# A change to a kernel

A Trainium2 kernel in Tile for eight cores. Each change is traced through the code before it is run; then its result is given, and at the end why.

## The inputs

From the reference program:

~~~python
D_MODEL = 2048
BATCH = 1
SEQ = 256
DEPTH = 1
MIX_WIDTH = D_MODEL
DA_WIDTH = MIX_WIDTH // 2
RW_WIDTH = MIX_WIDTH - DA_WIDTH
DA_HEADS = 8
DA_V_DIM = DA_WIDTH // DA_HEADS
DA_QK_DIM = DA_V_DIM // 2
RW_HEAD_SIZE = 64
RW_HEADS = RW_WIDTH // RW_HEAD_SIZE
RW_DECAY_LORA = 64
RW_A_LORA = 64
RW_GATE_LORA = 160
IN_COLS = 3 * DA_WIDTH + 3 * RW_WIDTH
Q_BLOCK = 128
N_GROUPS = 4
EXPERTS_PER_GROUP = 8
N_EXPERTS = N_GROUPS * EXPERTS_PER_GROUP
TOP_K_IN_GROUP = 2
D_EXPERT = 512
MOE_BLOCK = 128
NORM_EPS = 1e-6
LN_X_EPS = 64e-5
kernel_name = 'hybrid_diffattn_rwkv7_hmoe'
~~~

The reference program's inputs, by name, type and shape, before any split over the cores:

~~~text
x: bfloat16 [1, 256, 2048]
g_mix: bfloat16 [1, 2048]
w_in: bfloat16 [1, 2048, 6144]
w_out: bfloat16 [1, 2048, 2048]
da_lambda_q1: bfloat16 [1, 64]
da_lambda_k1: bfloat16 [1, 64]
da_lambda_q2: bfloat16 [1, 64]
da_lambda_k2: bfloat16 [1, 64]
da_subln_g: bfloat16 [1, 128]
rw_mu_x: bfloat16 [1, 3, 2048]
rw_mu_rkv: bfloat16 [1, 3, 1024]
rw_w0: bfloat16 [1, 1024]
rw_w1: bfloat16 [1, 2048, 64]
rw_w2: bfloat16 [1, 64, 1024]
rw_a0: bfloat16 [1, 1024]
rw_a1: bfloat16 [1, 2048, 64]
rw_a2: bfloat16 [1, 64, 1024]
rw_g1: bfloat16 [1, 2048, 160]
rw_g2: bfloat16 [1, 160, 1024]
rw_k_k: bfloat16 [1, 1024]
rw_k_a: bfloat16 [1, 1024]
rw_r_k: bfloat16 [1, 16, 64]
rw_ln_w: bfloat16 [1, 1024]
rw_ln_b: bfloat16 [1, 1024]
g_ffn: bfloat16 [1, 2048]
moe_w_group: bfloat16 [1, 2048, 4]
moe_b_group: bfloat16 [1, 4]
moe_w_expert: bfloat16 [1, 2048, 32]
moe_b_expert: bfloat16 [1, 4, 8]
moe_w_gate: bfloat16 [1, 32, 2048, 512]
moe_w_up: bfloat16 [1, 32, 2048, 512]
moe_w_down: bfloat16 [1, 32, 512, 2048]
g_final: bfloat16 [2048]
~~~

## The kernel

This version passes the check below. Parts that the changes do not touch are left out, as marked.

~~~python
import math
import numpy as np
import ml_dtypes
from concourse import mybir
import concourse.bass as bass
from concourse.masks import make_identity
BF = mybir.dt.bfloat16
F32 = mybir.dt.float32
F32R = mybir.dt.float32r
ALU = mybir.AluOpType
ACT = mybir.ActivationFunctionType
AX = mybir.AxisListType
GROUP = [list(range(8))]
DEPSYNC = mybir.DependencyInfo(mybir.DependencyClass.Sync, mybir.DependencyReason.DATA)
LAM_INIT = 0.8 - 0.6 * math.exp(0.0)
CH = 64
def input_shard_spec():
    E = ("core_a", "core_b", "hbm")
    return {
        "w_out": (None, None, E),
        "rw_w1": (None, None, E), "rw_a1": (None, None, E), "rw_g1": (None, None, E),
        "rw_w2": (None, None, E), "rw_a2": (None, None, E), "rw_g2": (None, None, E),
# ... lines 23 to 29 left out
    }
def _consts():
    p = np.arange(128)[:, None]
    f = np.arange(128)[None, :]
# ... lines 34 to 41 left out
    for o, base in [(j, j) for j in range(8)] + [(32 + j, 8 + j) for j in range(8)] + [(64 + 10 * (j % 2) + j // 2, 16 + j) for j in range(20)]:
        c1[base, o] = 1
        c1[36 + base, o] = c1[72 + base, o] = -1
        c2[36 + base, o] = c2[72 + base, o] = 1
    cols += [c1, c2]
    cb = np.concatenate([c.astype(np.float32) for c in cols], axis=1).astype(ml_dtypes.bfloat16)
# ... lines 48 to 53 left out
def kernel(tc, ins, outs):
    nc = tc.nc
    V, S, P, T, D = nc.vector, nc.scalar, nc.gpsimd, nc.tensor, nc.sync
# ... lines 57 to 60 left out
    with tc.sbuf_pool(name="keep", bufs=1) as kp, tc.sbuf_pool(name="ring", bufs=4) as ring:
        pA_cm, pD_cm = tc.psum_pool(name="psA", bufs=6), tc.psum_pool(name="psD", bufs=2)
        pools = {"A": pA_cm.__enter__(), "D": pD_cm.__enter__()}
        wk_cm = tc.sbuf_pool(name="wk", bufs=1)
        wk = wk_cm.__enter__()
        def ps(shape=(128, 512), dt=F32, w="A"):
            n = int(np.prod(shape[1:]))
            full = pools[w].tile([128, 512 if dt == F32 else 1024], dt, tag="bank", name="bank")
            ap = full[0:shape[0], 0:n]
            if len(shape) == 3:
                ap = ap.rearrange("p (a b) -> p a b", a=shape[1])
            elif len(shape) == 4:
                ap = ap.rearrange("p (a b c) -> p a b c", a=shape[1], b=shape[2])
            return ap
        idb_t = kp.tile([128, 128], BF, name="idb_t")
        idf_t = kp.tile([128, 128], F32, name="idf_t")
        idb, idf = idb_t[:], idf_t[:]
        for t_ in (idb, idf):
            P.memset(t_, 0.0)
            make_identity(nc, t_, nomemset=True)
        mid_cm = tc.sbuf_pool(name="mid", bufs=1)
        ep = mid_cm.__enter__()
        K = 1024
        R2, R1 = 0, 28 * K
        xt = ep.tile([128, 2, 2048], BF, name="xt", offset=R1)
        for b in range(2):
            D.dma_start(out=xt[:, b], in_=ins["x"][0, b * 128:(b + 1) * 128, :])
        gm = wk.tile([128, 16], BF, name="gm")
        S.dma_start(out=gm[:], in_=ins["g_mix"][0].rearrange("(p k) -> p k", p=128))
        mux = wk.tile([128, 3, 16], BF, name="mux")
        S.dma_start(out=mux[:], in_=ins["rw_mu_x"][0].rearrange("m (p k) -> p m k", p=128))
        lr = ep.tile([128, 16 * 36], BF, name="lr", offset=R1 + 8 * K)
# ... lines 93 to 95 left out
        S.dma_start(out=l_w, in_=ins["rw_w1"][0].rearrange("(p k) c -> p k c", p=128))
        S.dma_start(out=l_a, in_=ins["rw_a1"][0].rearrange("(p k) c -> p k c", p=128))
        S.dma_start(out=l_g, in_=ins["rw_g1"][0].rearrange("(p k) c -> p k c", p=128))
        S.preload_act_table_set("natural_log_exp_and_others")
        win = {q: ep.tile([128, 16, 128], BF, name=f"win{q}", offset=(R1 + K * (22 + 4 * (q - 3)) if q > 2 else R2 + K * (16 + 4 * q))) for q in (3, 4, 5, 0, 1, 2)}
        def load_win(q):
            return D.dma_start(out=win[q][:], in_=ins["w_in"][0].rearrange("(p k) c -> p k c", p=128)[:, :, bass.ds(pid * 128 + 1024 * q, 128)])
        load_win(3)
        cb = kp.tile([128, cb_np.shape[1]], BF, name="cb")
# ... lines 105 to 107 left out
        pr = wk.tile([16, 128], BF, name="pr")
        P.memset(pr[:], 0.0)
        def load_pr():
            P.dma_start(out=pr[0:3, :], in_=ins["rw_mu_rkv"][0])
            for i, n in enumerate(("rw_w0", "rw_a0", "rw_k_k", "rw_k_a", "rw_ln_w", "rw_ln_b")):
                P.dma_start(out=pr[3 + i:4 + i, :], in_=ins[n][0:1, :])
            P.dma_start(out=pr[9:10, :], in_=ins["rw_r_k"][0].rearrange("h n -> (h n)").rearrange("(o n) -> o n", o=1))
        w2w = kp.tile([128, 128], BF, name="w2w")
        w2a = kp.tile([128, 128], BF, name="w2a")
        g2 = kp.tile([128, 2, 128], BF, name="g2")
# ... lines 118 to 123 left out
        load_win(0)
        m_su = cb[:, 0:128]
        m_si = cb[:, 128:256]
        m_lev = [cb[:, 384 + 128 * i:512 + 128 * i] for i in range(6)]
        m_rank = cb[:, 1152:1280]
        eps_t = kp.tile([128, 6], F32, name="eps_t")
        for i, v in enumerate((1e-6, 64e-5, 0.0, 1.0, -0.5)):
            V.memset(eps_t[:, i:i + 1], v)
        eps6, eps_ln, one_b, mhalf = eps_t[:, 0:1], eps_t[:, 1:2], eps_t[:, 3:4], eps_t[:, 4:5]
        ones_t = kp.tile([128, 128], F32, name="ones_t")
        V.memset(ones_t[:], 1.0)
        ones = ones_t[:]
        onesb_t = kp.tile([128, 128], BF, name="onesb_t")
        V.memset(onesb_t[:], 1.0)
        onesb = onesb_t[:]
        estk_t = wk.tile([128, 64], F32, name="estk_t")
        rst_t = wk.tile([128, 4, 64], F32, name="rst_t")
        V.memset(rst_t[:], 1.0)
        V.memset(rst_t[:, :, 0:1], 0.0)
        rst = rst_t[:].rearrange("p c s -> p (c s)")
        sc = wk.tile([128, 257], F32, name="sc")
        V.memset(sc[:, 0:1], 0.0)
        raws = [wk.tile([128, 257], F32, name=f"raw{i}") for i in range(3)]
        for t_ in raws:
            V.memset(t_[:, 0:1], 0.0)
        zwa = wk.tile([128, 256], F32, name="zwa")
        zg = wk.tile([128, 2, 256], F32, name="zg")
        V.memset(zg[:], 0.0)
        LW = ep.tile([128, 16, 128], BF, name="LW", offset=R1 + 18 * K)
        P.memset(LW[:, :, 108:128], 0.0)
        ltmp = ep.tile([128, 16, 36], F32, name="ltmp", offset=R1 + 9728)
# ... lines 155 to 157 left out
        P.tensor_copy(LW[:, :, 36:72], ltmp[:])
        P.tensor_tensor(LW[:, :, 72:108], ltmp[:], LW[:, :, 36:72], op=ALU.subtract)
        load_pr()
        AZ, RZ, BZ, KZ, VZ, YZ = (wk.tile([128, 4, 2, CH], F32, name=n) for n in ("AZ", "RZ", "BZ", "KZ", "VZ", "YZ"))
        qz = wk.tile([128, 2, 256], F32, name="qz")
        kd = wk.tile([128, 256], F32, name="kd")
        vt = wk.tile([128, 2, 128], F32, name="vt")
        cfx = wk.tile([128, 3, 128], F32, name="cfx")
        P.tensor_copy(cfx[:, 1:3].rearrange("p a f -> p (a f)"), cb[:, 1280:1536])
        P.tensor_copy(cfx[:, 0], cb[:, 256:384])
        blk1, c1, c2 = cfx[:, 0], cfx[:, 1], cfx[:, 2]
        w2wf, w2af, g2f = (wk.tile(sh, F32, name=n) for n, sh in (("w2wf", [128, 128]), ("w2af", [128, 128]), ("g2f", [128, 2, 128])))
        P.tensor_copy(w2wf[:], w2w[:])
        P.tensor_copy(w2af[:], w2a[:])
        P.tensor_copy(g2f[:], g2[:])
        ENG = mybir.EngineType
        ms = tc.manual_schedule(engines={ENG.PE, ENG.Activation, ENG.DVE})
        ms.__enter__()
        gmf = wk.tile([128, 16], F32, name="gmf")
        V.tensor_copy(gmf[:], gm[:])
        XT = ep.tile([128, 16, 2, 256], BF, name="XT", offset=R2)
        ssx = wk.tile([128, 2], F32, name="ssx")
        junk = ep.tile([128, 2048], BF, name="junk", offset=R1 + 14 * K)
        junk2 = ep.tile([128, 2048], BF, name="junk2", offset=R2 + 28 * K - 4 * K)
        pts = []
        def tr(k4):
            pt = ps((128, 4, 256), BF)
            for k in range(4):
                for b in range(2):
                    T.transpose(pt[:, k, b * 128:(b + 1) * 128], xt[:, b, k4 * 4 + k::16], idb)
            pts.append(pt)
        def hilo(ka):
            for k in range(4):
                for k4 in (ka, ka + 1):
                    kt = k4 * 4 + k
                    S.activation(XT[:, kt, 0, :], pts[k4][:, k, :], ACT.Copy, scale=gmf[:, kt:kt + 1])
                    V.scalar_tensor_tensor(XT[:, kt, 1, :], pts[k4][:, k, :], gmf[:, kt:kt + 1], XT[:, kt, 0, :], op0=ALU.mult, op1=ALU.subtract)
        def mm(pp, w, k0, k1):
            for kt in range(k0, k1):
                for hl in range(2):
                    T.matmul(pp, lhsT=w[:, kt, :], rhs=XT[:, kt, hl, :], start=(kt == 0 and hl == 0), stop=(kt == 15 and hl == 1))
        for k4 in range(4):
            tr(k4)
        hilo(0)
        S.activation(junk[:], xt[:, 0, :], ACT.Square, accum_out=ssx[:, 0:1])
        V.scalar_tensor_tensor(junk2[:], xt[:, 1, :], 1.0, xt[:, 1, :], op0=ALU.mult, op1=ALU.mult, accum_out=ssx[:, 1:2])
        hilo(2)
        ko = [0, 4, 1, 5, 2, 6, 3, 7, 8, 12, 9, 13, 10, 14, 11, 15]
        pr0 = ps((128, 256))
        pl = ps((128, 256))
        def mmo(pp, w, i0, i1):
            for i in range(i0, i1):
                kt = ko[i]
                for hl in range(2):
                    T.matmul(pp, lhsT=w[:, kt, :], rhs=XT[:, kt, hl, :], start=(i == 0 and hl == 0), stop=(i == 15 and hl == 1))
        mmo(pr0, win[3], 0, 12)
        mmo(pl, LW, 0, 12)
        mmo(pl, LW, 12, 16)
        mmo(pr0, win[3], 12, 16)
        lnx = wk.tile([128, 2], F32, name="lnx")
        rsx = wk.tile([128, 2], F32, name="rsx")
        S.activation(lnx[:], ssx[:], ACT.Ln, bias=eps6, scale=1.0 / 2048)
        S.activation(rsx[:], lnx[:], ACT.Exp, scale=-0.5)
        dg = wk.tile([128, 2, 128], F32, name="dg")
        for b in range(2):
            V.tensor_scalar(dg[:, b, :], idf, rsx[:, b:b + 1], None, op0=ALU.mult)
        V.tensor_tensor(estk_t[:], idf[:, 0:64], idf[:, 64:128], op=ALU.add)
        estk = estk_t[:]
        prb = ps((128, 256))
        T.matmul(prb, lhsT=ones, rhs=dg[:].rearrange("p b c -> p (b c)"), start=True, stop=True)
        rbc = kp.tile([128, 256], F32, name="rbc")
        S.copy(rbc[:], prb)
        ppt = ps((128, 16), BF)
        T.transpose(ppt, pr[:], idb[0:16, 0:16])
        prm = kp.tile([128, 16], F32, name="prm")
        V.tensor_copy(prm[:], ppt)
# ... lines 234 to 236 left out
        omka = kp.tile([128, 1], F32, name="omka")
# ... lines 238 to 241 left out
        T.matmul(pz, lhsT=c1, rhs=sc[:, 1:257], start=True, stop=False)
        T.matmul(pz, lhsT=c2, rhs=sc[:, 0:256], start=False, stop=True)
        mm(pp1, win[4], 0, 16)
        zl = wk.tile([128, 256], F32, name="zl")
        ze = wk.tile([128, 256], F32, name="ze")
        V.tensor_scalar(ze[:], pz, -40.0, None, op0=ALU.max)
        V.tensor_scalar(ze[0:32, :], ze[0:32, :], 2.0, None, op0=ALU.mult)
        S.activation(ze[:], ze[:], ACT.Exp, scale=-1.0)
        S.copy(zl[32:64, :], pz[32:64, :])
        S.activation(ze[:], ze[:], ACT.Ln, bias=one_b)
        S.activation(zl[0:32, :], ze[0:32, :], ACT.Exp, scale=-1.0)
        S.activation(zl[64:96, :], ze[64:96, :], ACT.Exp, scale=-1.0)
        zl_done = V.tensor_scalar(zl[0:32, :], zl[0:32, :], 2.0, -1.0, op0=ALU.mult, op1=ALU.add)
        with tc.collective(replica_groups=GROUP, shared_outs=[zwa[:], zg[:]], sems=1) as cc:
            (recv,) = cc.sems
            inc = 0
            for dst, src in ((zwa[0:64, :], zl[0:8, :]), (zwa[64:128, :], zl[32:40, :]),
                             (zg[0:80, 0, :], zl[64:74, :]), (zg[0:80, 1, :], zl[74:84, :])):
                inc += cc.remote_dma_broadcast_einops(dst, src, remote_sem=recv, repeat="R p f -> S (R p) f")
            cc.wait_inc(recv, inc, acquire=[zwa[:], zg[:]])
        for t_ in (BZ, KZ, VZ, AZ, RZ):
# ... lines 263 to 265 left out
        tc.add_manual_dep(load_win(1).ins, zl_done.ins.name, DEPSYNC, reason="the broadcast first")
        load_win(2)
        pr2 = wk.tile([4, 128], BF, name="pr2")
# ... lines 269 to 271 left out
        lamr = wk.tile([1, 4, 64], BF, name="lamr")
        for i, n in enumerate(("da_lambda_q1", "da_lambda_k1", "da_lambda_q2", "da_lambda_k2")):
            D.dma_start(out=lamr[:, i, :], in_=ins[n][0:1, :])
        alib = wk.tile([128, 256], F32, name="alib")
        D.dma_start(out=alib[:], in_=al_d[bass.ds(pid, 1)].rearrange("o p f -> (o p) f"))
        wo = kp.tile([128, 16, 256], BF, name="wo")
        D.dma_start(out=wo[:], in_=ins["w_out"][0].rearrange("(k p) c -> p k c", p=128))
        xs = kp.tile([128, 2, 256], BF, name="xs")
        D.dma_start(out=xs[:], in_=ins["x"][0].rearrange("(b p) c -> p b c", p=128)[:, :, bass.ds(pid * 256, 256)])
        wr = kp.tile([128, 2, 36], BF, name="wr")
        D.dma_start(out=wr[:, :, 0:4], in_=ins["moe_w_group"][0].rearrange("(a p) g -> p a g", p=128))
        D.dma_start(out=wr[:, :, 4:36], in_=ins["moe_w_expert"][0].rearrange("(a p) g -> p a g", p=128))
        grow = kp.tile([1, 512], BF, name="grow")
        D.dma_start(out=grow[:, 0:256], in_=ins["g_ffn"][0:1, :])
        D.dma_start(out=grow[:, 256:512], in_=ins["g_final"].rearrange("(o n) -> o n", o=1))
        brow = kp.tile([1, 36], BF, name="brow")
# ... lines 288 to 290 left out
        def load_piece(kind, e, pool):
            if kind == "d":
                w = pool.tile([128, 8192], BF, tag="w", name="w").rearrange("p (k c) -> p k c", k=4)
                src = ins["moe_w_down"][0, e].rearrange("(k p) c -> p k c", p=128)
                parts = [(w[:, q], src[:, q]) for q in range(4)]
            else:
                w = pool.tile([128, 8192], BF, tag="w", name="w").rearrange("p (k c) -> p k c", k=16)
                src = ins["moe_w_gate" if kind == "g" else "moe_w_up"][0, e].rearrange("(k p) c -> p k c", p=128)
                parts = [(w[:, 4 * q:4 * q + 4], src[:, 4 * q:4 * q + 4]) for q in range(4)]
            for o, i in parts:
                dm = D.dma_start(out=o, in_=i)
                if len(wdmas) >= 2:
                    tc.add_manual_dep(dm.ins, wdmas[-2].ins.name, DEPSYNC, reason="pace")
                wdmas.append(dm)
            return w
        wseq = {}
# ... lines 307 to 311 left out
        NRING = 4
        for o in order[:NRING]:
            wseq[o] = load_piece(*o, ring)
        def shifted(i, pp):
            raw = raws[i]
            V.tensor_tensor(raw[:, 1:257], pp, rbc[:], op=ALU.mult)
            df = wk.tile([128, 256], F32, name="df")
            V.tensor_tensor(df[:], raw[:, 0:256], raw[:, 1:257], op=ALU.subtract)
            o = wk.tile([128, 256], F32, name=f"rkv{i}")
            V.scalar_tensor_tensor(o[:], df[:], c_mu[i], raw[:, 1:257], op0=ALU.mult, op1=ALU.add)
            return o
        r_ = shifted(0, pr0)
        k_ = shifted(1, pp1)
        ms.__exit__(None, None, None)
        ms = tc.manual_schedule(engines={ENG.PE})
        ms.__enter__()
        pp2 = ps((128, 256))
        mm(pp2, win[5], 0, 3)
        wk0 = wk
        wk = ep
        moff = [R1]
        m2off = [R2]
        def wt(name, shape=(128, 256), dt=F32, at=None):
            nb = int(np.prod(shape[1:])) * (2 if dt == BF else 4)
            nb = (nb + 31) // 32 * 32
            o = moff[0] if at is None else at
            if at is None:
                moff[0] += nb
            return wk.tile(list(shape), dt, name=name, offset=o)
        def wt2(name, shape=(128, 256), dt=F32):
            nb = (int(np.prod(shape[1:])) * (2 if dt == BF else 4) + 31) // 32 * 32
            m2off[0] += nb
            return wk.tile(list(shape), dt, name=name, offset=m2off[0] - nb)
        da = {}
        def da_steps():
# ... lines 347 to 358 left out
            for b in range(2):
                for kt in range(16):
                    for hl in range(2):
                        T.matmul(pv[:, b], lhsT=XT[:, kt, hl, b * 128:(b + 1) * 128], rhs=win[2][:, kt, :], start=(kt == 0 and hl == 0), stop=(kt == 15 and hl == 1))
                    if kt % 4 == 3:
                        yield
            for b in range(2):
                V.tensor_scalar(vt[:, b], pv[:, b], rsx[:, b:b + 1], None, op0=ALU.mult)
            lam4 = wk0.tile([1, 2, 64], F32, name="lam4")
            V.tensor_tensor(lam4[:], lamr[:, 0::2, :], lamr[:, 1::2, :], op=ALU.mult)
            lams = wk0.tile([1, 2], F32, name="lams")
            V.tensor_reduce(lams[:], lam4[:], axis=AX.X, op=ALU.add)
            S.activation(lams[:], lams[:], ACT.Exp)
            lamn = wk0.tile([1, 1], F32, name="lamn")
            V.tensor_tensor(lamn[:], lams[:, 1:2], lams[:, 0:1], op=ALU.subtract)
            V.tensor_scalar(lamn[:], lamn[:], -LAM_INIT, None, op0=ALU.add)
            ppt2 = ps((128, 4), BF, w="D")
            T.transpose(ppt2, pr2[:], idb[0:4, 0:4])
            prm2 = kp.tile([128, 4], F32, name="prm2")
            V.tensor_copy(prm2[:], ppt2)
            da["prm2"] = prm2
            plm = ps((128, 1), w="D")
            T.matmul(plm, lhsT=ones[0:1, :], rhs=lamn[:], start=True, stop=True)
            nlam = wk0.tile([128, 1], F32, name="nlam")
            V.tensor_copy(nlam[:], plm)
            csub = wk0.tile([128, 1], F32, name="csub")
            V.tensor_scalar(csub[:], prm2[:, 0:1], 1.0 - LAM_INIT, None, op0=ALU.mult)
            yield
            aT = wt("aT", (128, 2, 256), at=da_off + 4096)
            smt = [wt(f"sm{qb}", (128, 2, 256), at=da_off + 2048 * qb) for qb in range(2)]
            for qb in (1, 0):
                nk = 128 * (qb + 1)
                sm = smt[qb]
                mx = wk0.tile([128, 2], F32, name=f"mx{qb}")
                zz = wk0.tile([128, 2], F32, name=f"zz{qb}")
                for j in range(2):
                    psc = ps((128, 256), w="D")
                    T.matmul(psc[:, 0:nk], lhsT=qz[:, j, qb * 128:(qb + 1) * 128], rhs=kd[:, 0:nk], start=True, stop=True)
                    V.scalar_tensor_tensor(sm[:, j, 0:nk], psc[:, 0:nk], 0.125, alib[:, 256 - nk:256], op0=ALU.mult, op1=ALU.add)
                V.tensor_reduce(mx[:], sm[:, :, 0:nk], axis=AX.X, op=ALU.max, negate=True)
                for j in range(2):
                    S.activation(sm[:, j, 0:nk], sm[:, j, 0:nk], ACT.Exp, bias=mx[:, j:j + 1], accum_out=zz[:, j:j + 1])
                V.reciprocal(zz[:], zz[:])
                V.tensor_tensor(zz[:, 1:2], zz[:, 1:2], nlam[:], op=ALU.mult)
                V.tensor_scalar(sm[:, 0, 0:nk], sm[:, 0, 0:nk], zz[:, 0:1], None, op0=ALU.mult)
                V.scalar_tensor_tensor(sm[:, 0, 0:nk], sm[:, 1, 0:nk], zz[:, 1:2], sm[:, 0, 0:nk], op0=ALU.mult, op1=ALU.add)
                yield
            for qb in (1, 0):
                for kb in range(qb + 1):
                    pt = ps((128, 128), w="D")
                    T.transpose(pt, smt[qb][:, 0, kb * 128:(kb + 1) * 128], idf)
                    S.copy(aT[:, kb, qb * 128:(qb + 1) * 128], pt)
                yield
            po = ps((128, 256), w="D")
            T.matmul(po[:, 0:128], lhsT=vt[:, 0], rhs=aT[:, 0, 0:128], start=True, stop=True)
            T.matmul(po[:, 128:256], lhsT=vt[:, 0], rhs=aT[:, 0, 128:256], start=True, stop=False)
            T.matmul(po[:, 128:256], lhsT=vt[:, 1], rhs=aT[:, 1, 128:256], start=False, stop=True)
            oda, osq = wt("oda", at=da_off + 6144), wt("osq", at=da_off + 7168)
            S.copy(oda[:], po)
            V.tensor_tensor(osq[:], oda[:], oda[:], op=ALU.mult)
            yield
            pos = ps((128, 256), w="D")
            T.matmul(pos, lhsT=ones, rhs=osq[:], start=True, stop=True)
            S.activation(osq[:], pos, ACT.Ln, bias=eps6, scale=1.0 / 128)
            S.activation(osq[:], osq[:], ACT.Exp, scale=-0.5)
            V.scalar_tensor_tensor(oda[:], oda[:], csub[:], osq[:], op0=ALU.mult, op1=ALU.mult)
            odh = wk0.tile([128, 2, 256], BF, name="odh")
            S.copy(odh[:, 0], oda[:])
            V.tensor_tensor(odh[:, 1], oda[:], odh[:, 0], op=ALU.subtract)
            da["odh"] = odh
            OD = wt2("OD", (128, 8, 2, 256), BF)
# ... lines 430 to 436 left out
        steps = da_steps()
        def fill(n):
            for _ in range(n):
                next(steps, None)
        kk, sq, rn = wt("kk"), wt("sq"), wt("rn")
        S.activation(sq[:], k_[:], ACT.Square, scale=c_kk)
        mm(pp2, win[5], 3, 7)
        pss = ps((128, 256))
        T.matmul(pss, lhsT=blk1, rhs=sq[:], start=True, stop=True)
        V.tensor_scalar(rn[:], pss, 1e-24, None, op0=ALU.max)
        S.activation(rn[:], rn[:], ACT.Ln)
        S.activation(rn[:], rn[:], ACT.Exp, scale=-0.5)
        V.scalar_tensor_tensor(kk[:], k_[:], c_kk, rn[:], op0=ALU.mult, op1=ALU.mult)
        mm(pp2, win[5], 7, 10)
        pwa = ps((128, 2, 256))
        T.matmul(pwa[:, 0], lhsT=w2wf[:], rhs=zwa[:], start=True, stop=True)
        T.matmul(pwa[:, 1], lhsT=w2af[:], rhs=zwa[:], start=True, stop=True)
        da_off = moff[0]
        sg2 = wt("sg2", (128, 2, 256))
        V.tensor_scalar(sg2[:, 0], pwa[:, 0], c_w0, -80.0, op0=ALU.add, op1=ALU.max)
        V.tensor_scalar(sg2[:, 1], pwa[:, 1], c_a0, -80.0, op0=ALU.add, op1=ALU.max)
        S.activation(sg2[:], sg2[:], ACT.Exp, scale=-1.0)
        S.activation(sg2[:], sg2[:], ACT.Ln, bias=one_b)
        eld, av, e1 = wt("eld"), wt("av"), wt("e1")
        S.activation(eld[:], sg2[:, 0], ACT.Exp, scale=-1.0, bias=mhalf)
        S.activation(av[:], sg2[:, 1], ACT.Exp, scale=-1.0)
        S.activation(e1[:], eld[:], ACT.Exp)
        cl, ecl, encl = wt("cl"), wt("ecl"), wt("encl")
        V.tensor_tensor_scan(cl[:], rst, eld[:], 0.0, op0=ALU.mult, op1=ALU.subtract)
        kke = wt("kke")
        V.scalar_tensor_tensor(kke[:], kk[:], -1.0, e1[:], op0=ALU.mult, op1=ALU.mult)
# ... lines 468 to 470 left out
        P.tensor_tensor(k2[:], k2[:], k_[:], op=ALU.mult)
        S.activation(ecl[:], cl[:], ACT.Exp)
        S.activation(encl[:], cl[:], ACT.Exp, scale=-1.0)
        def c4(ap):
            return ap.rearrange("p (c s) -> p c s", c=4)
        def f2(ap):
            return ap.rearrange("p h s -> p (h s)")
        hsl = [slice(0, 64), slice(64, 128)]
        AR = wt("AR", (128, 4, 2, CH))
        V.tensor_tensor(AR[:, :, 0], c4(kke[:]), c4(ecl[:]), op=ALU.mult)
        for h, sl in enumerate(hsl):
            V.tensor_tensor(BZ[sl, :, h, :], c4(bv[sl, :]), c4(encl[sl, :]), op=ALU.mult)
        V.tensor_tensor(AR[:, :, 1], c4(r_[:]), c4(ecl[:]), op=ALU.mult)
        for h, sl in enumerate(hsl):
            P.tensor_tensor(KZ[sl, :, h, :], c4(k2[sl, :]), c4(encl[sl, :]), op=ALU.mult)
        mm(pp2, win[5], 10, 16)
        v_ = shifted(2, pp2)
        fill(7)
        RBT, AKT, RKT = wt("RBT", (128, 4, 128)), wt("AKT", (128, 4, 128)), wt("RKT", (128, 4, 128))
        pB, pK = ps((128, 4, 2, 64)), ps((128, 4, 2, 64))
        def products(zt, pp):
            for c in range(4):
                T.matmul(pp[:, c].rearrange("p a t -> p (a t)"), lhsT=f2(zt[:, c]), rhs=AR[:, c].rearrange("p a t -> p (a t)"), start=True, stop=True)
        products(BZ, pB)
        def expand(eng, dst, src, mask, cs=slice(0, 4)):
            n = cs.stop - cs.start
            return eng.tensor_tensor(dst.rearrange("p c (h t) -> p c h t", h=2), src[:, cs].unsqueeze(2).to_broadcast([128, n, 2, 64]),
                                     mask.rearrange("p (h t) -> p h t", h=2).unsqueeze(1).to_broadcast([128, n, 2, 64]), op=ALU.mult)
        lev_off = moff[0]
        NTc = wt("NTc", (128, 4, 64))
        ntl = [wt(f"ntl{i}", (128, 4, 128), F32R if i else F32) for i in range(6)]
        expand(V, ntl[0][:], pB[:, :, 0], m_lev[0])
        S.copy(NTc[:], pB[:, :, 0])
        expand(V, ntl[1][:], pB[:, :, 0], m_lev[1])
        for i in range(2, 6):
            expand(P, ntl[i][:], NTc, m_lev[i])
        fill(1)
        products(KZ, pK)
        for h, sl in enumerate(hsl):
            S.copy(VZ[sl, :, h, :], c4(v_[sl, :]))
            S.copy(AZ[sl, :, h, :], AR[sl, :, 0])
            S.copy(RZ[sl, :, h, :], AR[sl, :, 1])
        idbc = idb.unsqueeze(1).to_broadcast([128, 2, 128])
        tt_off = moff[0]
        st = []
        for hf in range(2):
            cs = slice(2 * hf, 2 * hf + 2)
            TT = wt(f"TT0_{hf}", (128, 2, 128), F32R)
            V.tensor_tensor(TT[:], ntl[0][:, cs], idbc, op=ALU.add)
            pt = ps((128, 2, 128))
            for c in range(2):
                T.transpose(pt[:, c], ntl[0][:, 2 * hf + c], idf)
            TM = wt(f"TM0_{hf}", (128, 2, 128), F32R)
            V.tensor_tensor(TM[:], pt, idbc, op=ALU.add)
            st.append([TT, TM])
        WW = [wt(f"WW{hf}", (128, 2, 128), F32R) for hf in range(2)]
        TTn = [wt(f"TT1_{hf}", (128, 2, 128), F32R) for hf in range(2)]
        TMn = [wt(f"TM1_{hf}", (128, 2, 128), F32R) for hf in range(2)]
        TTL = wt("TTL", (128, 4, 128))
        DG, BT, KT = wt("DG", (128, 4, 128), at=R1 + 14 * K), wt("BT", (128, 4, 128)), wt("KT", (128, 4, 128))
        XX, Vt = wt("XX", (128, 4, 192)), wt("Vt", (128, 4, 64), at=R1 + 2 * K)
        def side(i):
            if i == 1:
                for pp, a, dst in ((pK, 0, AKT), (pB, 1, RBT), (pK, 1, RKT)):
                    expand(V, dst[:], pp[:, :, a], m_si if a else m_su)
                for c in range(4):
                    P.tensor_scalar(DG[:, c], idf, ecl[:, 64 * c + 63:64 * c + 64], None, op0=ALU.mult)
                pvt = ps((128, 4, 64))
                for c in range(4):
                    T.matmul(pvt[:, c], lhsT=f2(VZ[:, c]), rhs=estk, start=True, stop=True)
                S.copy(Vt[:], pvt)
            elif i in (2, 3, 4):
                src, dst = ((AZ, XX[:, :, 64:192]), (BZ, BT[:]), (KZ, KT[:]))[i - 2]
                pt = ps((128, 4, 128))
                for c in range(4):
                    if src is AZ:
                        T.transpose(pt[:, c], f2(src[:, c]), idf)
                    else:
                        T.matmul(pt[:, c], lhsT=f2(src[:, c]), rhs=DG[:, c], start=True, stop=True)
                S.copy(dst, pt)
            if i == 2:
                pak = ps((128, 4, 64))
                for c in range(4):
                    T.matmul(pak[:, c], lhsT=AKT[:, c], rhs=Vt[:, c], start=True, stop=True)
                S.copy(XX[:, :, 0:64], pak)
        for i in range(1, 6):
            last = i == 5
            for hf in range(2):
                pwm = ps((128, 2, 128))
                for c in range(2):
                    T.matmul(pwm[:, c], lhsT=ntl[i][:, 2 * hf + c], rhs=st[hf][1][:, c], start=True, stop=True)
                V.tensor_tensor(WW[hf][:], pwm, idbc, op=ALU.add)
            fill(1)
            side(i)
            for hf in range(2):
                TT, TM = st[hf]
                W = WW[hf]
                pt2 = ps((128, 2, 128))
                for c in range(2):
                    T.matmul(pt2[:, c], lhsT=W[:, c], rhs=TT[:, c], start=True, stop=True)
                if last:
                    (S.copy if hf else V.tensor_copy)(TTL[:, 2 * hf:2 * hf + 2], pt2)
                    continue
                pt1 = ps((128, 2, 128))
                for c in range(2):
                    T.matmul(pt1[:, c], lhsT=TT[:, c], rhs=W[:, c], start=True, stop=True)
                S.copy(TMn[hf][:], pt1)
                (S.copy if hf else V.tensor_copy)(TTn[hf][:], pt2)
                st[hf] = [TTn[hf], TMn[hf]]
                TTn[hf], TMn[hf] = TT, TM
            fill(2)
        fill(1)
        bo = sq
        bnv, gt = wt2("bnv"), wt2("gt")
        V.scalar_tensor_tensor(bo[:], k2[:], c_rk, r_[:], op0=ALU.mult, op1=ALU.mult)
        CG, AH, Bc = wt2("CG", (128, 4, 192)), wt2("AH", (128, 4, 256)), wt2("Bc", (128, 4, 64))
        Ss = [wt2(f"Ss{c}", (128, 64)) for c in range(3)]
        Yt = wt2("Yt", (128, 4, 64))
        for c in range(4):
            pcg = ps((128, 192))
            T.matmul(pcg, lhsT=TTL[:, c], rhs=XX[:, c], start=True, stop=True)
            (V.tensor_copy if c % 2 else S.copy)(CG[:, c], pcg)
        fill(1)
        pbo = ps((128, 256))
        T.matmul(pbo, lhsT=blk1, rhs=bo[:], start=True, stop=True)
        V.tensor_tensor(bnv[:], pbo, v_[:], op=ALU.mult)
        P.tensor_scalar(bnv[:], bnv[:], c_lnb, None, op0=ALU.add)
        for c in range(4):
            if c < 3:
                pb = ps((128, 64))
                T.matmul(pb, lhsT=KT[:, c], rhs=Vt[:, c], start=True, stop=False)
                T.matmul(pb, lhsT=BT[:, c], rhs=CG[:, c, 0:64], start=False, stop=True)
                S.copy((Bc[:, c] if c else Ss[0][:]), pb)
            if c:
                pah = ps((128, 2, 128))
                if c < 3:
                    T.matmul(pah[:, 0], lhsT=CG[:, c, 64:192], rhs=BT[:, c], start=True, stop=True)
                T.matmul(pah[:, 1], lhsT=CG[:, c, 64:192], rhs=RBT[:, c], start=True, stop=True)
                if c < 3:
                    V.tensor_tensor(AH[:, c, 0:128], pah[:, 0], DG[:, c], op=ALU.add)
                V.tensor_tensor(AH[:, c, 128:256], pah[:, 1], f2(RZ[:, c]), op=ALU.add)
        fill(2)
        for c in range(1, 3):
            pS = ps((128, 64))
# ... lines 615 to 621 left out
        for c in range(4):
            py = ps((128, 64))
            T.matmul(py, lhsT=RKT[:, c], rhs=Vt[:, c], start=True, stop=False)
            T.matmul(py, lhsT=RBT[:, c], rhs=CG[:, c, 0:64], start=False, stop=(c == 0))
            if c:
                T.matmul(py, lhsT=AH[:, c, 128:256], rhs=Ss[c - 1][:], start=False, stop=True)
            S.copy(Yt[:, c], py)
        fill(2)
        mn, vr = wt2("mn", (128, 4)), wt2("vr", (128, 4))
        yc, y2 = wt2("yc", (128, 4, 64)), wt2("y2", (128, 4, 64))
# ... lines 632 to 634 left out
        V.tensor_reduce(vr[:], y2[:], axis=AX.X, op=ALU.add)
        S.activation(vr[:], vr[:], ACT.Ln, bias=eps_ln, scale=1.0 / 64)
        S.activation(vr[:], vr[:], ACT.Exp, scale=-0.5)
        for h, sl in enumerate(hsl):
            V.tensor_tensor(YZ[sl, :, h, :], yc[sl], vr[sl].unsqueeze(2).to_broadcast([64, 4, 64]), op=ALU.mult)
        fill(100)
        pyc = ps((128, 4, 64))
        for c in range(4):
# ... lines 643 to 646 left out
        S.copy(orh[:, 0], orw[:])
        V.tensor_tensor(orh[:, 1], orw[:], orh[:, 0], op=ALU.subtract)
        odh = da["odh"]
        ms.__exit__(None, None, None)
        OD = da["OD"]
        OR = wt("OR", (128, 8, 2, 256), BF, at=lev_off)
# ... lines 653 to 664 left out
        hs = kp.tile([128, 2, 256], F32, name="hs")
        for b in range(2):
            V.tensor_tensor(hs[:, b], phs[b], xs[:, b], op=ALU.add)
        mid_cm.__exit__(None, None, None)
        wk_cm.__exit__(None, None, None)
        pD_cm.__exit__(None, None, None)
        pA_cm.__exit__(None, None, None)
        late_cm = tc.sbuf_pool(name="late", bufs=1, reuse_waits="tile")
        ring2_cm = tc.sbuf_pool(name="ring2", bufs=3, reuse_waits="tile")
        wk = late_cm.__enter__()
        def wt(name, shape=(128, 256), dt=F32):
            return wk.tile(list(shape), dt, name=name)
        ring2 = ring2_cm.__enter__()
        pE_cm = tc.psum_pool(name="psE", bufs=8, reuse_waits="tile")
        pools["A"] = pE_cm.__enter__()
        for o in order[NRING:NRING + 3]:
            wseq[o] = load_piece(*o, ring2)
        for o in order[NRING + 3:]:
            wseq[o] = load_piece(*o, ring)
        iot_t = kp.tile([128, 64], F32, name="iot_t")
        P.iota(iot_t[:], pattern=[[1, 64]], base=0, channel_multiplier=0, allow_small_or_imprecise_dtypes=True)
        iot = iot_t[:]
        rev_t = kp.tile([128, 8], F32, name="rev_t")
        V.tensor_scalar(rev_t[:], iot[:, 0:8], -1.0, 8.0, op0=ALU.mult, op1=ALU.add)
        rev8 = rev_t[:]
        pgr = ps((128, 512))
        T.matmul(pgr, lhsT=onesb[0:1, :], rhs=grow[:], start=True, stop=True)
        gbc = kp.tile([128, 2, 256], F32, name="gbc")
        S.copy(gbc[:].rearrange("p a f -> p (a f)"), pgr)
        pbr = ps((128, 36))
        T.matmul(pbr, lhsT=onesb[0:1, :], rhs=brow[:], start=True, stop=True)
        bbc = kp.tile([128, 36], F32, name="bbc")
        S.copy(bbc[:], pbr)
        wrf = kp.tile([128, 2, 36], F32, name="wrf")
# ... lines 699 to 701 left out
        for b in range(2):
            for a in range(2):
                T.transpose(pht[:, a, b], hs[:, b, a * 128:(a + 1) * 128], idf)
        hT = wk.tile([128, 2, 256], F32, name="hT")
        S.copy(hT[:], pht.rearrange("p a b c -> p a (b c)"))
        lgs = wk.tile([128, 2, 37], F32, name="lgs")
# ... lines 708 to 712 left out
        hsq = wk.tile([128, 256], F32, name="hsq")
        for b in range(2):
            S.activation(hsq[:], hs[:, b], ACT.Square, accum_out=lgs[:, b, 36:37])
        hg = wk.tile([128, 2, 256], BF, name="hg")
        P.tensor_tensor(hg[:], hs[:], gbc[:, 0].unsqueeze(1).to_broadcast([128, 2, 256]), op=ALU.mult)
        LG = wk.tile([128, 8, 74], F32, name="LG")
        HA = wk.tile([128, 8, 512], BF, name="HA", tag="b8a")
# ... lines 720 to 729 left out
        rst2 = wt("rst2", (128, 2))
        S.activation(rst2[:].unsqueeze(2), lg[:, :, 36:37], ACT.Ln, bias=eps6, scale=1.0 / 2048)
        S.activation(rst2[:], rst2[:], ACT.Exp, scale=-0.5)
        le = wt("le", (128, 2, 36))
        for b in range(2):
            V.scalar_tensor_tensor(le[:, b], lg[:, b, 0:36], rst2[:, b:b + 1], bbc[:], op0=ALU.mult, op1=ALU.add)
        def bc(ap, n):
            return ap.unsqueeze(2).to_broadcast([128, 2, n])
        def first_argmax(x, n, nm):
            m, eq, m2 = wt(f"{nm}m", (128, 2)), wt(f"{nm}e", (128, 2, n)), wt(f"{nm}m2", (128, 2))
            V.tensor_reduce(m[:], x, axis=AX.X, op=ALU.max)
            V.tensor_tensor(eq[:], x, bc(m[:], n), op=ALU.is_equal)
            V.tensor_tensor(eq[:], eq[:], rev8[:, 0:n].unsqueeze(1).to_broadcast([128, 2, n]), op=ALU.mult)
            V.tensor_reduce(m2[:], eq[:], axis=AX.X, op=ALU.max)
            V.tensor_tensor(eq[:], eq[:], bc(m2[:], n), op=ALU.is_equal)
            return m, eq
        gm_, ohg = first_argmax(le[:, :, 0:4], 4, "fg")
        ex4 = wt("ex4", (128, 2, 4))
        V.tensor_tensor(ex4[:], le[:, :, 0:4], bc(gm_[:], 4), op=ALU.subtract)
        S.activation(ex4[:], ex4[:], ACT.Exp)
        zg4 = wt("zg4", (128, 2))
# ... lines 751 to 753 left out
        for g in range(4):
            V.tensor_tensor((sel if g == 0 else selt)[:], le[:, :, 4 + 8 * g:12 + 8 * g], ohg[:, :, g:g + 1].to_broadcast([128, 2, 8]), op=ALU.mult)
            if g:
                V.tensor_tensor(sel[:], sel[:], selt[:], op=ALU.add)
# ... lines 758 to 760 left out
        e2, g1_, g2_ = wt("e2", (128, 2)), wt("g1_", (128, 2)), wt("g2_", (128, 2))
        V.tensor_tensor(e2[:], m2[:], m1[:], op=ALU.subtract)
        S.activation(e2[:], e2[:], ACT.Exp)
        V.scalar_tensor_tensor(g1_[:], e2[:], 1.0, zg4[:], op0=ALU.add, op1=ALU.mult)
# ... lines 765 to 790 left out
        Pg = wk.tile([128, 2, 4, 64], BF, name="Pg")
        Pw = wk.tile([128, 2, 4, 64], BF, name="Pw")
# ... lines 793 to 796 left out
        PT_ = wk.tile([128, 2, 256], BF, name="PT_")
# ... lines 798 to 802 left out
        XE = wk.tile([128, 16, 256], BF, name="XE", tag="b8b")
# ... lines 804 to 813 left out
        HD = wk.tile([128, 4, 4, 128], BF, name="HD")
        P.memset(HD[:], 0.0)
        DN = wk.tile([128, 2, 2048], BF, name="DN", tag="b8c")
        for pr_ in range(2):
            for e in (2 * pr_, 2 * pr_ + 1):
# ... lines 819 to 824 left out
                sg = wk.tile([128, 4, 64], F32, name=f"sg{e % 2}")
# ... lines 826 to 840 left out
        MO = wk.tile([128, 8, 2, 256], BF, name="MO")
# ... lines 842 to 847 left out
        MR = wk.tile([128, 8, 512], BF, name="MR", tag="b8c")
# ... lines 849 to 855 left out
        yf = wk.tile([128, 2, 256], F32, name="yf")
        V.tensor_tensor(yf[:], pf, hs[:], op=ALU.add)
        fin = wk.tile([128, 260], F32, name="fin")
# ... lines 859 to 861 left out
        FA = wk.tile([128, 8, 258], F32, name="FA", tag="b8b")
# ... lines 863 to 870 left out
        OUT = wk.tile([128, 2, 8, 256], BF, name="OUT", tag="b8a")
# ... lines 872 to 882 left out
~~~

## The check

Each version is built for the chip and then run in the instruction-level simulator with its race detector on. The run must end, and the outputs must be finite and agree with the reference within bounds. A version can fail by a data race, a semaphore race, a deadlock, NaN or inf, wrong values, a read of memory that it has not written, or a refusal by the build. The simulator fills memory that was never written with NaN and refuses most reads of bytes that still belong to an earlier tile. Tile gives a tile its slot at its first write; tiles of one tag take their slots in the order in which the code first writes them, while other ready work may be reordered; a deadlock over slots is found when the kernel is built. The race detector takes semaphore waits and drains, with what follows from them, as order. Queue order serves between TensorE's matmuls and transposes, except in the row-tile case below; on another engine it does not order a compute instruction's write after an earlier compute instruction's read, whatever the distance. It also counts as data races, when nothing orders them, two engines on one PSUM bank and 32-partition quadrant, reads included; two matmuls from different row tiles of one tiling mode into one bank and quadrant; and two Pool instructions in which different Q7 cores both read or both write the same 16 partitions, the cores being counted from each operand's start partition. A wait on an engine's compute instruction covers its earlier compute instructions. Most reads of SBUF or PSUM bytes last written under another tensor's name are refused, padding included.

## Change 1, to the kernel above

~~~diff
--- before.py
+++ after.py
@@ -136,6 +136,12 @@
         onesb_t = kp.tile([128, 128], BF, name="onesb_t")
         V.memset(onesb_t[:], 1.0)
         onesb = onesb_t[:]
+        iot_t = kp.tile([128, 64], F32, name="iot_t")
+        P.iota(iot_t[:], pattern=[[1, 64]], base=0, channel_multiplier=0, allow_small_or_imprecise_dtypes=True)
+        iot = iot_t[:]
+        rev_t = kp.tile([128, 8], F32, name="rev_t")
+        V.tensor_scalar(rev_t[:], iot[:, 0:8], -1.0, 8.0, op0=ALU.mult, op1=ALU.add)
+        rev8 = rev_t[:]
         estk_t = wk.tile([128, 64], F32, name="estk_t")
         rst_t = wk.tile([128, 4, 64], F32, name="rst_t")
         V.memset(rst_t[:], 1.0)
@@ -171,38 +177,32 @@
         P.tensor_copy(w2af[:], w2a[:])
         P.tensor_copy(g2f[:], g2[:])
         ENG = mybir.EngineType
-        ms = tc.manual_schedule(engines={ENG.PE, ENG.Activation, ENG.DVE})
+        ms = tc.manual_schedule(engines={ENG.PE, ENG.Activation, ENG.DVE, ENG.Pool})
         ms.__enter__()
         gmf = wk.tile([128, 16], F32, name="gmf")
         V.tensor_copy(gmf[:], gm[:])
         XT = ep.tile([128, 16, 2, 256], BF, name="XT", offset=R2)
         ssx = wk.tile([128, 2], F32, name="ssx")
         junk = ep.tile([128, 2048], BF, name="junk", offset=R1 + 14 * K)
-        junk2 = ep.tile([128, 2048], BF, name="junk2", offset=R2 + 28 * K - 4 * K)
-        pts = []
-        def tr(k4):
-            pt = ps((128, 4, 256), BF)
-            for k in range(4):
-                for b in range(2):
-                    T.transpose(pt[:, k, b * 128:(b + 1) * 128], xt[:, b, k4 * 4 + k::16], idb)
-            pts.append(pt)
-        def hilo(ka):
-            for k in range(4):
-                for k4 in (ka, ka + 1):
-                    kt = k4 * 4 + k
-                    S.activation(XT[:, kt, 0, :], pts[k4][:, k, :], ACT.Copy, scale=gmf[:, kt:kt + 1])
-                    V.scalar_tensor_tensor(XT[:, kt, 1, :], pts[k4][:, k, :], gmf[:, kt:kt + 1], XT[:, kt, 0, :], op0=ALU.mult, op1=ALU.subtract)
+        def hilo(k, k4):
+            kt = k4 * 4 + k
+            S.activation(XT[:, kt, 0, :], pts[k4][:, k, :], ACT.Copy, scale=gmf[:, kt:kt + 1])
+            V.scalar_tensor_tensor(XT[:, kt, 1, :], pts[k4][:, k, :], gmf[:, kt:kt + 1], XT[:, kt, 0, :], op0=ALU.mult, op1=ALU.subtract)
         def mm(pp, w, k0, k1):
             for kt in range(k0, k1):
                 for hl in range(2):
                     T.matmul(pp, lhsT=w[:, kt, :], rhs=XT[:, kt, hl, :], start=(kt == 0 and hl == 0), stop=(kt == 15 and hl == 1))
-        for k4 in range(4):
-            tr(k4)
-        hilo(0)
         S.activation(junk[:], xt[:, 0, :], ACT.Square, accum_out=ssx[:, 0:1])
-        V.scalar_tensor_tensor(junk2[:], xt[:, 1, :], 1.0, xt[:, 1, :], op0=ALU.mult, op1=ALU.mult, accum_out=ssx[:, 1:2])
-        hilo(2)
-        ko = [0, 4, 1, 5, 2, 6, 3, 7, 8, 12, 9, 13, 10, 14, 11, 15]
+        pts = [ps((128, 4, 256), BF) for _ in range(4)]
+        for b in range(2):
+            for k4 in range(4):
+                for k in range(4):
+                    T.transpose(pts[k4][:, k, b * 128:(b + 1) * 128], xt[:, b, k4 * 4 + k::16], idb)
+        for k in range(4):
+            for k4 in range(4):
+                hilo(k, k4)
+        S.activation(junk[:], xt[:, 1, :], ACT.Square, accum_out=ssx[:, 1:2])
+        ko = [4 * k4 + k for k in range(4) for k4 in range(4)]
         pr0 = ps((128, 256))
         pl = ps((128, 256))
         def mmo(pp, w, i0, i1):
@@ -322,9 +322,6 @@
             return o
         r_ = shifted(0, pr0)
         k_ = shifted(1, pp1)
-        ms.__exit__(None, None, None)
-        ms = tc.manual_schedule(engines={ENG.PE})
-        ms.__enter__()
         pp2 = ps((128, 256))
         mm(pp2, win[5], 0, 3)
         wk0 = wk
@@ -502,8 +499,11 @@
         expand(V, ntl[0][:], pB[:, :, 0], m_lev[0])
         S.copy(NTc[:], pB[:, :, 0])
         expand(V, ntl[1][:], pB[:, :, 0], m_lev[1])
+        DG = wt("DG", (128, 4, 128))
         for i in range(2, 6):
             expand(P, ntl[i][:], NTc, m_lev[i])
+        for c in range(4):
+            P.tensor_scalar(DG[:, c], idf, ecl[:, 64 * c + 63:64 * c + 64], None, op0=ALU.mult)
         fill(1)
         products(KZ, pK)
         for h, sl in enumerate(hsl):
@@ -511,7 +511,6 @@
             S.copy(AZ[sl, :, h, :], AR[sl, :, 0])
             S.copy(RZ[sl, :, h, :], AR[sl, :, 1])
         idbc = idb.unsqueeze(1).to_broadcast([128, 2, 128])
-        tt_off = moff[0]
         st = []
         for hf in range(2):
             cs = slice(2 * hf, 2 * hf + 2)
@@ -527,14 +526,14 @@
         TTn = [wt(f"TT1_{hf}", (128, 2, 128), F32R) for hf in range(2)]
         TMn = [wt(f"TM1_{hf}", (128, 2, 128), F32R) for hf in range(2)]
         TTL = wt("TTL", (128, 4, 128))
-        DG, BT, KT = wt("DG", (128, 4, 128), at=R1 + 14 * K), wt("BT", (128, 4, 128)), wt("KT", (128, 4, 128))
+        BT, KT = wt("BT", (128, 4, 128)), wt("KT", (128, 4, 128))
         XX, Vt = wt("XX", (128, 4, 192)), wt("Vt", (128, 4, 64), at=R1 + 2 * K)
+        def side_dve(i):
+            if i < 4:
+                pp, a, dst = ((pK, 0, AKT), (pB, 1, RBT), (pK, 1, RKT))[i - 1]
+                expand(V, dst[:], pp[:, :, a], m_si if a else m_su)
         def side(i):
             if i == 1:
-                for pp, a, dst in ((pK, 0, AKT), (pB, 1, RBT), (pK, 1, RKT)):
-                    expand(V, dst[:], pp[:, :, a], m_si if a else m_su)
-                for c in range(4):
-                    P.tensor_scalar(DG[:, c], idf, ecl[:, 64 * c + 63:64 * c + 64], None, op0=ALU.mult)
                 pvt = ps((128, 4, 64))
                 for c in range(4):
                     T.matmul(pvt[:, c], lhsT=f2(VZ[:, c]), rhs=estk, start=True, stop=True)
@@ -561,7 +560,7 @@
                     T.matmul(pwm[:, c], lhsT=ntl[i][:, 2 * hf + c], rhs=st[hf][1][:, c], start=True, stop=True)
                 V.tensor_tensor(WW[hf][:], pwm, idbc, op=ALU.add)
             fill(1)
-            side(i)
+            side_dve(i)
             for hf in range(2):
                 TT, TM = st[hf]
                 W = WW[hf]
@@ -578,7 +577,8 @@
                 (S.copy if hf else V.tensor_copy)(TTn[hf][:], pt2)
                 st[hf] = [TTn[hf], TMn[hf]]
                 TTn[hf], TMn[hf] = TT, TM
-            fill(2)
+            side(i)
+            fill(2 if i < 5 else 1)
         fill(1)
         bo = sq
         bnv, gt = wt2("bnv"), wt2("gt")
@@ -681,12 +681,6 @@
             wseq[o] = load_piece(*o, ring2)
         for o in order[NRING + 3:]:
             wseq[o] = load_piece(*o, ring)
-        iot_t = kp.tile([128, 64], F32, name="iot_t")
-        P.iota(iot_t[:], pattern=[[1, 64]], base=0, channel_multiplier=0, allow_small_or_imprecise_dtypes=True)
-        iot = iot_t[:]
-        rev_t = kp.tile([128, 8], F32, name="rev_t")
-        V.tensor_scalar(rev_t[:], iot[:, 0:8], -1.0, 8.0, op0=ALU.mult, op1=ALU.add)
-        rev8 = rev_t[:]
         pgr = ps((128, 512))
         T.matmul(pgr, lhsT=onesb[0:1, :], rhs=grow[:], start=True, stop=True)
         gbc = kp.tile([128, 2, 256], F32, name="gbc")
~~~

### Trace

1. The hunks, in order.
   - `iot_t`/`rev_t` (`kp`, 256 B and 32 B) move from the MoE part to the setup.
   - Pool joins `manual_schedule`.
   - `junk2` goes. Transposes run b-major into four `pts` banks; `hilo(k, k4)`, `ko` and the squares are reordered.
   - The schedule scope no longer shrinks to PE after `k_`.
   - `DG` leaves `at=R1 + 14 * K` for its own bytes after `ntl`, and is written earlier by Pool.
   - `tt_off` goes.
   - The three `expand` calls over pK/pB spread over i=1,2,3 in `side_dve`. `side(i)` moves behind the hf loop, and the last fill is 1.

2. Setup. `P.iota` writes all of `iot_t`, then `V.tensor_scalar(rev_t[:], iot[:, 0:8], ...)` reads 8 columns. That is a cross-engine pair on one named tile, so Tile emits the wait. Both tiles live in `kp`, which stays open until the router's `first_argmax` reads `rev8`. All operands are SBUF, so Pool may write them. Closed.

3. Transposes. Is each XT source complete before it is read? For b=0, k4=0..3, k=0..3, sixteen transposes write columns 0:128 of each k slot; b=1 writes 128:256. One bank holds 4*256 BF16 = 2048 B. `hilo(0,0)` reads `pts[0][:, 0, :]`, both halves, and Tile tracks all its writers. Each transpose has an aligned, even run of 128 elements; the Trainium skill's PSUM page says such transposes overwrite and place every element properly. Four banks plus `pr0` and `pl` make six, and `prb` takes a bank after its `hilo` readers, which precede it in code.

4. Do ScalarE and VectorE collide on one `pts` bank? ScalarE on (k=0,k4=1) touches bank 1 while VectorE handles (0,0) in bank 0. If ScalarE reaches (1,0) while VectorE still reads bank 0, the pair shares a bank; Tile serialises same-bank accesses of two engines within a tensor. Closed by that tracking.

5. `ko = [4 * k4 + k for k in range(4) for k4 in range(4)]` gives 0,4,8,12,1,5,...,15: all sixteen once, in hilo order. `start` falls at i=0 and `stop` at i=15, so the sums are unchanged. `mmo(…,0,12)` then 12..16 covers both groups.

6. Squares. Both write `junk` (R1+14K to R1+18K) and separate columns of `ssx`. The two writes of `junk` are a write-after-write on one tile on ScalarE, which Tile tracks. `lnx` reads `ssx` after both. The `junk` range stays clear of `xt` (to R1+8K), `ltmp` (to R1+12032 B) and `LW` (from R1+18K).

7. Pool and the wider scope. Fixed program order needs every awaited producer earlier in the code. The first broadcast needs `zl`, written earlier; `KZ`, `k2` and `expand(P, …)` read tiles written above them. The zeroing lines after the broadcast are partly left out, but stand before their uses. Queue order only adds waits pointing backwards in the code, so no cycle arises from engine order alone.

8. `DG`. At `lev_off`, `NTc` is 1 KiB and six `ntl` are 12 KiB, so DG begins at lev_off+13K, before `TT0_0`. `ecl` is written by `S.activation(ecl[:], cl[:], ACT.Exp)` well before. With `da_off` = R1+3K, `ecl` lies at da_off+6144, where `oda` later lands; `oda` is written in a late DA step, after DG's reads in code, and a release covers it. `OR` takes 8 KiB from lev_off and misses DG. DG is first used in `side(3)`. No ordering fault is found here.

9. PSUM slots across the delayed expands. pB stays live to i=2 and pK to i=3. For i=1: two `pwm`, then `pt2`, `pt1`, `pvt`. Could `pt2` wait for pB, whose reader stands later on VectorE? With slots taken from a free set, pB and pK hold two of six and four rotate; the two initial `pt` and both `pwm` have readers already in the code, so `pt2` finds a bank. A fixed rotation would stall here (pB is #0, `pt2` #6), but Tile draws slots from its free pool. From i=4 all six rotate. Closed on that rule.

10. `side` order. AKT is written at `side_dve(1)`, Vt and DG by i=1; `side(2)` reads AZ, AKT and Vt; `side(3)` reads BZ, DG; `side(4)` reads KZ, DG. RBT (i=2) and RKT (i=3) are read only after the loop. `pak` writes XX columns 0:64 and the transposes 64:192, both before CG.

11. Fills: loop total falls from 15 to 14, and `fill(100)` drains the rest. The DA code is partly left out; the `pv` part, its last printed reader of XT, takes eight yields, and whether it comes before 23 fills depends on the unseen start.

12. Space. DG now adds 2048 B to `mid`. Old DG at R1+14K coincides with AR if the hidden lines allocate two 1 KiB tiles; then XX ends at R1+56K, which is 84K = 86016 B. `ring` is 65536 B. Printed `kp` tiles sum to about 22144 B, with the 2496 B of `gbc`, `bbc`, `wrf` first used after `mid` closes. Printed `wk` tiles sum to about 38816 B, taking `rkv2` and the second `df` into `mid`, since `shifted` then sees `wk = ep`. The sum is 212512 B against about 208 KiB, before the offset-free `df`/`rkv2` (2048 B, which may lie in unused bytes of `mid`) and unseen tiles such as `orh`. So the margin may be as small as about 300 B, or negative if those add to the extent; the late `kp` tiles may equally not have to coexist. The total cannot be formed from the printed lines.

13. Removed names: `junk2` and `tt_off` have no remaining printed reader.

14. Weighing. Dataflow and ordering close, apart from the unseen start of the DA code. The riskiest new access is `P.tensor_scalar(DG[:, c], idf, ecl[...])` into its own bytes, closed by `DG = wt("DG", (128, 4, 128))` standing ahead of it and `ecl` written earlier. The remaining danger is a refusal over space, which the printed lines do not establish. The forecast is a pass, with refusal as the main alternative.

Verdict before the run: it passes the check (chance of passing: 64 in 100).

### Result

The version was refused by the build.

~~~text
ValueError: Not enough space for pool "mid" with 86 kb per partition, max_allocated=0 in MemoryType.SB. There was 84.3125 kb per partition left
Pool allocated at kernel.py:82
~~~

## Trying a fix

Step 12 left this open: `mid` asks for 86 kb with 84.3125 kb left, 1.6875 kb short, and `DG`'s new bytes add 2 kb. Its old bytes at `R1 + 14 * K` now stand empty; `BT`, written only in `side(3)`, fits that older lifetime.

~~~diff
--- before.py
+++ after.py
@@ -527,5 +527,5 @@
         TMn = [wt(f"TM1_{hf}", (128, 2, 128), F32R) for hf in range(2)]
         TTL = wt("TTL", (128, 4, 128))
-        BT, KT = wt("BT", (128, 4, 128)), wt("KT", (128, 4, 128))
+        BT, KT = wt("BT", (128, 4, 128), at=R1 + 14 * K), wt("KT", (128, 4, 128))
         XX, Vt = wt("XX", (128, 4, 192)), wt("Vt", (128, 4, 64), at=R1 + 2 * K)
         def side_dve(i):
~~~

`BT` no longer advances `moff`, so `KT` and `XX` return to their former offsets and `mid` should need 84 kb, leaving 0.3125 kb. The readers of `AR` stand before `side(3)`, and `BT` is last read no later than `DG` was, so the sharing should hold. The remaining risk is an ordering or bank fault in the wider manual schedule, or an unprinted use of `tt_off`, that the refusal hid. Chance of passing: 84 in 100.

The patched version passed the check.

The run confirms that moving `BT` alone makes the pool fit and that nothing else in the change fails the check; the patched version was not run on a chip. The patch cures the fault. "Its old bytes at `R1 + 14 * K` now stand empty" is loose: `AR` likely lies there, so `BT` gives up bytes of its own and waits for `AR`'s last reads. `KT` would likely do as well.

## Why change 1 failed

A tile that `wt` places with `at=` leaves `moff[0]` alone; one without it pushes every later tile up, and the pool is as large as its furthest end. Before the change `at=R1 + 14 * K` kept `DG` out of that sum. The offset-free `df` and `rkv2`, which `shifted(2, pp2)` takes from `mid` after `wk = ep`, likely add their 2 KiB beyond the end of `XX`.

On a chip. The build refuses this version, so no program exists and nothing reaches a chip.

The trace in hindsight. Step 12 went wrong. It reached 84K, a remainder that gave a margin of about 300 B, and the two extra tiles, then let them go with "which may lie in unused bytes of `mid`". No gap was looked for.

The printed offsets show none. `XT` and `win` 0 to 2 fill R2 to 28K, and on the step's own count for the unseen lines `wt` lays tiles end to end from R1 to R1+56K. So `df` and `rkv2` turn 84K into 86K, against the 86496 B that the step's own sums leave. What the build found left is 86336 B, only 160 B less.

"The total cannot be formed" was therefore too weak: on the step's own counts, late `kp` tiles included, the sum with `df` and `rkv2` already exceeded the limit. The step's other way out, that the 2496 B of late `kp` tiles need not coexist with `mid`, would have left room, but the 86336 B that the build found left lies so near to the sum which counts them that they most likely are reserved from the start. Step 14 compounded this by naming `DG = wt("DG", (128, 4, 128))` as the line that closes the riskiest access, when it is the line that overfills the pool.

The recounted `kp` and `wk` sums, 22144 B and 38816 B, hold. The ordering concerns of steps 8 to 10 did not materialise: the patched version passed with the same schedule.

To carry over. When a change drops an explicit offset from a tile in a hand-packed pool, add its bytes to the pool's end, together with every offset-free tile that a helper takes after the pool variable is rebound. Count such tiles as free only if they share a tag with another tile of that pool.
